# A change to a kernel

A Trainium2 kernel in raw Bass. Each change is traced through the code before it is run; then its result is given, and at the end why.

## The inputs

From the reference program:

~~~python
D_MODEL = 1024
BATCH = 1
SEQ = 256
DEPTH = 2
MEM_LEN = 256
EPS = 1e-6
N_A = DEPTH // 2
N_B = DEPTH - N_A
SSM_EXPAND = 2
D_INNER = SSM_EXPAND * D_MODEL
SSM_HEADDIM = 64
SSM_HEADS = D_INNER // SSM_HEADDIM
SSM_GROUPS = 4
SSM_HPG = SSM_HEADS // SSM_GROUPS
D_STATE = 128
D_CONV = 4
SSD_CHUNK = 256
CONV_DIM = D_INNER + 2 * SSM_GROUPS * D_STATE
IN_PROJ_DIM = D_INNER + CONV_DIM + SSM_HEADS
ATT_HEADS = 16
ATT_HEADDIM = D_MODEL // ATT_HEADS
MOBA_BLOCK = 256
MOBA_TOPK = 3
Q_CHUNK = 64
REL_BUCKETS = 32
REL_MAX_DIST = 128
MEM_HEADS = 4
MEM_HEADDIM = D_MODEL // MEM_HEADS
D_FF = -(-8 * D_MODEL // (3 * 256)) * 256
SEQ_ALIGN = 256
kernel_name = 'yoco_ssd_moba_hybrid'
_drawn_inputs = setup_inputs
def setup_inputs(seed: int = 0) -> dict:
    key = jax.random.key(seed)
    ks = jax.random.split(key, 32)
    f32 = jnp.float32
    D = D_MODEL
    def nrm(k, shape, fan_in):
        return jax.random.normal(k, shape, f32) * (fan_in ** -0.5)
    def gain(k, shape):
        return 1.0 + 0.05 * jax.random.normal(k, shape, f32)
    dt0 = jnp.exp(jax.random.uniform(ks[7], (N_A, SSM_HEADS), f32)
                  * (math.log(0.1) - math.log(0.001)) + math.log(0.001))
    dt0 = jnp.maximum(dt0, 1e-4)
    return {
        'x': jax.random.normal(ks[0], (BATCH, SEQ, D), f32),
        'mem': jax.random.normal(ks[1], (BATCH, MEM_LEN, D), f32),
        'mix_pre_g': gain(ks[2], (DEPTH, D)),
        'mix_post_g': gain(ks[3], (DEPTH, D)),
        'ssm_w_in': nrm(ks[4], (N_A, D, IN_PROJ_DIM), D),
        'ssm_conv_w': nrm(ks[5], (N_A, D_CONV, CONV_DIM), D_CONV),
        'ssm_conv_b': 0.01 * jax.random.normal(ks[6], (N_A, CONV_DIM), f32),
        'ssm_dt_bias': dt0 + jnp.log(-jnp.expm1(-dt0)),
        'ssm_a_log': jnp.log(jax.random.uniform(ks[8], (N_A, SSM_HEADS), f32, 1.0, 16.0)),
        'ssm_d': gain(ks[9], (N_A, SSM_HEADS)),
        'ssm_norm_g': gain(ks[10], (N_A, D_INNER)),
        'ssm_w_out': nrm(ks[11], (N_A, D_INNER, D), D_INNER),
        'kv_norm_g': gain(ks[12], (D,)),
        'w_kv': nrm(ks[13], (D, 2 * D), D),
        'moba_w_q': nrm(ks[14], (N_B, D, D), D),
        'moba_w_o': nrm(ks[15], (N_B, D, D), D),
        'rel_bias': 0.5 * jax.random.normal(ks[16], (REL_BUCKETS, ATT_HEADS), f32),
        'mem_norm_g': gain(ks[17], (D,)),
        'mem_pre_g': gain(ks[18], (DEPTH, D)),
        'mem_post_g': gain(ks[19], (DEPTH, D)),
        'mem_w_q': nrm(ks[20], (DEPTH, D, D), D),
        'mem_w_kv': nrm(ks[21], (DEPTH, D, 2 * D), D),
        'mem_w_o': nrm(ks[22], (DEPTH, D, D), D),
        'ffn_pre_g': gain(ks[23], (DEPTH, D)),
        'ffn_post_g': gain(ks[24], (DEPTH, D)),
        'ffn_w_gu': nrm(ks[25], (DEPTH, D, 2 * D_FF), D),
        'ffn_w_down': nrm(ks[26], (DEPTH, D_FF, D), D_FF),
    }
def setup_inputs(seed=0):
    import zlib
    import numpy as np
    out = dict(_drawn_inputs(seed))
    spreads = {}
    factors = {'ssm_conv_b': 4.614}
    for name, (base, spread) in spreads.items():
        noise = np.random.default_rng([zlib.crc32(name.encode()), seed]).standard_normal(out[name].shape)
        drawn = base * np.exp(spread * noise) if base else spread * noise
        out[name] = jnp.asarray(drawn.astype(out[name].dtype))
    for name, factor in factors.items():
        out[name] = (out[name] * factor).astype(out[name].dtype)
    return out
~~~

## The kernel

This version passes the check below. Parts that the changes do not touch are left out, as marked.

~~~python
import math
from contextlib import ExitStack
import concourse.bass as bass
from concourse import mybir
F32, F32R, BF16 = mybir.dt.float32, mybir.dt.float32r, mybir.dt.bfloat16
ALU = mybir.AluOpType
ACT = mybir.ActivationFunctionType
AX = mybir.AxisListType
P = 128
D = 1024
S = 256
ST = S // P
KD = D // P
EPS = 1e-6
DI = 2 * D
SSM_HEADS, SSM_GROUPS, NSTATE, HD = 32, 4, 128, 64
XT = DI // P
# ... lines 18 to 23 left out
AH = 16
MH = 4
BUCKETS, MAX_DIST = 32, 128
SLOTS = 4
UNIT = 2048
TC = UNIT // KD
MR = UNIT // D
# ... lines 31 to 45 left out
PIECES = [
    ("xbc", 0, 12), ("z", 0, 8), ("k0", 0, 4), ("v0", 0, 2), ("w_out", 0, 8), ("v0", 2, 2),
    ("q0", 0, 4), ("wo0", 0, 4), ("k1", 0, 2), ("gu0", 0, 22), ("down0", 0, 11), ("k1", 2, 2),
# ... lines 49 to 54 stand in the diff
for _name, _first, _count in PIECES:
    for _i in range(_first, _first + _count):
        U[(_name, _i)] = len(NAME_OF)
        NAME_OF.append((_name, _i))
NUNITS = len(NAME_OF)
# ... lines 60 to 65 left out
BANKED = [("params", 0), ("dt", 0)] + [n for n in NAME_OF if KIND[n[0]] != "M"]
V_OF = {n: v for v, n in enumerate(BANKED)}
FREED = []
# ... lines 69 to 78 left out
def program(nc, A, out):
    bias_rows = nc.dram_tensor("bias_rows", [AH, 3 * P], F32).ap()
# ... lines 81 to 105 left out
    with ExitStack() as ctx:
# ... lines 107 to 113 left out
        def sem(name):
            return ctx.enter_context(nc.semaphore(name))
        hi = place("w_hi", [P, SLOTS, UNIT], F32R)
        raw_at = at[0]
        raw = place("w_raw", [P, SLOTS, UNIT], F32)
        lo = place("w_lo", [P, SLOTS, UNIT], F32R, raw_at)
# ... lines 120 to 122 left out
        memT_hi = place("memT_hi", [P, KD, S], F32R)
        memT_lo = place("memT_lo", [P, KD, S], F32R)
        at_memK = at[0]
        memK = place("memK", [P, KD, S], F32)
        memV = place("memV", [P, ST, D], F32)
        post_row = place("post_row", [P, D], F32)
        pre_row = place("pre_row", [P, D], F32)
        ntmp = place("ntmp", [P, ST, D], F32)
# ... lines 131 to 133 left out
        stats = place("stats", [P, 6, 32], F32)
# ... lines 135 to 188 left out
        bank = ctx.enter_context(nc.psum_tensor("bank", [P, 8, 512], F32))
        msum = [bank[:, 4 + 2 * t:6 + 2 * t, :].rearrange("p b n -> p (b n)") for t in range(ST)]
        w_loaded = [sem(f"w_loaded{s}") for s in range(SLOTS)]
# ... lines 192 to 201 stand in the diff
        eps_made = sem("eps_made")
        stat_ready = sem("stat_ready")
        x_ready = sem("x_ready")
        u_ready = sem("u_ready")
        turned = sem("turned")
        turn_hi, turn_lo = sem("turn_hi"), sem("turn_lo")
        par_cleared = sem("par_cleared")
        par_turned = sem("par_turned")
        dtw_hi_done, dtw_lo_done, dt_mm = sem("dtw_hi_done"), sem("dtw_lo_done"), sem("dt_mm")
        dt_biased, dt_logged = sem("dt_biased"), sem("dt_logged")
        dt_ready, cum_mm, cum_hi, cum_ready = sem("dt_ready"), sem("cum_mm"), sem("cum_hi"), sem("cum_ready")
        brow_mm, brow_ready, brow_stored = sem("brow_mm"), sem("brow_ready"), sem("brow_stored")
        conv_first, conv_silu = sem("conv_first"), sem("conv_silu")
        cb_mm, cb_ready = sem("cb_mm"), sem("cb_ready")
        xtok_mm, xtok_ready = sem("xtok_mm"), sem("xtok_ready")
        row_mm, decay_ready, mt_ready = sem("row_mm"), sem("decay_ready"), sem("mt_ready")
        y_mm, y_ready, ysq_ready, ssq_mm, rs_ready = sem("y_mm"), sem("y_ready"), sem("ysq_ready"), sem("ssq_mm"), sem("rs_ready")
        yn_ready, y_hi_done, y_lo_done = sem("yn_ready"), sem("y_hi_done"), sem("y_lo_done")
        a_mm, a_neg, a_exp, a_norm = sem("a_mm"), sem("a_neg"), sem("a_exp"), sem("a_norm")
        a_turned, a_probT, a_out, a_hi, a_lo = sem("a_turned"), sem("a_probT"), sem("a_out"), sem("a_hi"), sem("a_lo")
        b_mm, b_neg, b_exp, b_norm = sem("b_mm"), sem("b_neg"), sem("b_exp"), sem("b_norm")
        b_turned, b_probT, b_out, b_hi, b_lo = sem("b_turned"), sem("b_probT"), sem("b_out"), sem("b_hi"), sem("b_lo")
        bias_loaded = sem("bias_loaded")
        h_hi, h_lo = sem("h_hi"), sem("h_lo")
        stored = sem("stored")
        class Own:
            def __init__(self, eng, s):
                self.eng, self.sem, self.n = eng, s, 0
            def mark(self, ins):
                ins.then_inc(self.sem, 1)
                self.n += 1
            def wait(self, i=0, per=0):
                self.eng.wait_ge(self.sem, self.n + i * per if per else self.n)
        TURN_GAIN = [A["mix_pre_g"][0], A["mem_norm_g"], A["mem_pre_g"][0], A["ffn_pre_g"][0],
                     A["mix_pre_g"][1], A["kv_norm_g"], A["mem_pre_g"][1], A["ffn_pre_g"][1]]
        POST_GAIN = [A["mix_post_g"][0], A["mem_post_g"][0], A["ffn_post_g"][0],
# ... lines 238 to 243 stand in the diff
            return bass.AP(row.tensor, row.offset, [[0, P]] + [list(d) for d in row.ap])
        block = ctx.enter_context(nc.Block())
        @block.sync
        def _(sp):
            def load(u, slot_out=None):
                name, i = NAME_OF[u]
                if u >= SLOTS:
                    sp.wait_ge(w_used, u - SLOTS + 1)
# ... lines 252 to 258 stand in the diff
            sp.dma_start(par_rows[0:CT, 1, :], A["ssm_conv_b"][0].rearrange("(c p) -> c p", p=P)).then_inc(par_loaded, 16)
            sp.dma_start(par_rows[G_ROW:G_ROW + XT, 1, :], A["ssm_norm_g"][0].rearrange("(c p) -> c p", p=P)).then_inc(par_loaded, 16)
            sp.dma_start(d_pair[D_ROW:D_ROW + XT, :], A["ssm_d"][0].rearrange("(c e) -> c e", e=2)).then_inc(par_loaded, 16)
# ... lines 262 to 267 stand in the diff
            pool.dma_start(pre_row[:], every_row(TURN_GAIN[0])).then_inc(pre_loaded, 16)
            pool.wait_ge(u_ready, 2)
            pool.dma_start(pre_row[:], every_row(TURN_GAIN[1])).then_inc(pre_loaded, 16)
            pool.dma_start(dt_row[:, 0, :], every_row(A["ssm_dt_bias"][0])).then_inc(rows_loaded, 16)
            pool.dma_start(dt_row[:, 1, :], every_row(A["ssm_a_log"][0])).then_inc(rows_loaded, 16)
            pool.dma_start(memV[:], mem_t).then_inc(mem_loaded, 16)
            pool.dma_start(hot[:], A["consts"][0:BUCKETS, C_HOT:C_END]).then_inc(rows_loaded, 16)
            pool.dma_start(relb[:], A["rel_bias"]).then_inc(rows_loaded, 16)
            pool.dma_start(post_row[:], every_row(POST_GAIN[0])).then_inc(post_loaded, 16)
            pool.wait_ge(brow_ready, 1)
            pool.dma_start(bias_rows, brows[:]).then_inc(brow_stored, 16)
            for n in range(6):
                turn = POST_TURN[n]
                if turn is not None:
                    pool.wait_ge(u_ready, 2 * turn)
                    pool.dma_start(pre_row[:], every_row(TURN_GAIN[turn])).then_inc(pre_loaded, 16)
                if n < 5:
                    pool.wait_ge(x_ready, 2 * n + 2)
                    pool.dma_start(post_row[:], every_row(POST_GAIN[n + 1])).then_inc(post_loaded, 16)
                if n == 2:
                    pool.wait_ge(w_used, last_unit("down0") + 1)
                    pool.wait_ge(brow_stored, 16)
                    for c0, c, base in ((0, S, 0), (S, P, P)):
                        src = bass.AP(bias_rows.tensor, base, [[1, P], [3 * P, AH], [1, c]])
# ... lines 292 to 301 stand in the diff
            tri_ones = const[:, C_TRI:C_TRI + S]
            def product(dst, passes, first, last):
                for n, (a, b) in enumerate(passes):
# ... lines 305 to 312 stand in the diff
                        ins = product(bank[:, b, c * S:(c + 1) * S],
# ... lines 314 to 321 stand in the diff
                        ins = product(bank[:, b, t * TC:(t + 1) * TC],
                                      [(ah, hi[:, slot, cols]), (ah, lo[:, slot, cols]), (al, hi[:, slot, cols])],
                                      k == 0, k == KD - 1)
                return ins
            def banked(name, i, act_hi, act_lo):
                u, v = U[(name, i)], V_OF[(name, i)]
                e, n = FREED[v - 2]
                pe.wait_ge(t_out[e], n)
                pe.wait_ge(w_lo_done, u + 1)
                f = t_unit if KIND[name] == "T" else v_unit
                f(u % SLOTS, v % 2, act_hi, act_lo).then_inc(w_used, 1)
# ... lines 333 to 338 stand in the diff
                    e, n = FREED[v]
                    pe.wait_ge(t_out[e], n)
                with pe.Fori(0, iters) as i:
                    for j in range(5):
                        if j:
                            e, n = free_of_slot(j, i)
                            pe.wait_ge(t_out[e], n)
                        if j < 4:
                            pe.wait_ge(w_lo_done, i * 4 + (u0 + j + 1))
# ... lines 348 to 375 stand in the diff
            pe.wait_ge(par_loaded, 80)
            pe.wait_ge(consts_made, 1)
# ... lines 378 to 383 left out
            for t in range(ST):
                for k in range(KD):
                    ah, al = actT_hi[:, k, t * P:(t + 1) * P], actT_lo[:, k, t * P:(t + 1) * P]
# ... lines 387 to 396 left out
            product(bank[0:SSM_HEADS, 3, P:S], [(adt[:, 1, :], tri_ones[:, 0:P])], False, True).then_inc(cum_mm, 1)
            turn(1)
            loop_t("z", 2, lambda j, i: ("act", i * 4 + j))
            pe.wait_ge(rows_loaded, 64)
            pe.wait_ge(cum_ready, 1)
# ... lines 402 to 408 stand in the diff
                    h = 2 * j + e
                    pe.wait_ge(mt_ready, h + 1)
# ... lines 411 to 419 left out
            def ssd_ssq(j):
# ... lines 421 to 423 left out
                product(bank[:, 7, 0:S], [(tri_ones[:, P:S], ycum[:, j % 2, :])], j % GT == 0, j % GT == GT - 1).then_inc(ssq_mm, 1)
            for j in range(XT + 2):
                if j < XT:
                    g = j // GT
                    if j % GT == 0:
# ... lines 429 to 434 left out
                        product(bank[:, 2, S:CAUS], [(Bt[:, P:S], Ct[:, P:S])], True, True).then_inc(cb_mm, 1)
# ... lines 436 to 442 left out
                    for e in range(2):
# ... lines 444 to 448 left out
                        for dst, l0, l1 in ((row[:, 0:S], 0, S), (row[:, S:CAUS], P, S)):
                            pe.matmul(dst, one, cumT_hi[:, l0:l1], start=True, stop=False, skip_group_check=True)
# ... lines 451 to 467 stand in the diff
                    e, n = FREED[V_OF[(f"{name}{layer}", 3)]]
                    pe.wait_ge(t_out[e], n)
# ... lines 470 to 509 left out
                m_part(f"down{layer}", hT_hi, hT_lo, lambda i: pe.wait_ge(h_lo, 11 * layer + i + 1))
            turn_done(2)
# ... lines 512 to 523 stand in the diff
            fill("v1", 0)
            turn_done(5)
# ... lines 526 to 529 left out
            pe.wait_ge(t_out[e], n)
            for s in range(pairs + 2):
# ... lines 532 to 548 left out
                if s >= 2:
# ... lines 550 to 553 left out
                    for a in range(2):
                        rows = slice(a * HD, (a + 1) * HD)
                        cols = slice((2 * p + a) * HD, (2 * p + a + 1) * HD)
                        pe.matmul(bank[rows, 2 + p % 2, 0:S], mV[:, 0, cols], scT[:, p % 2, a, 0:S], start=True, stop=False, skip_group_check=True)
                        ins = pe.matmul(bank[rows, 2 + p % 2, P:S], mV[:, 1, cols], scT[:, p % 2, a, S:CAUS], start=False, stop=True, skip_group_check=True)
# ... lines 559 to 566 stand in the diff
            m_part("wo1", actT_hi, actT_lo, lambda i: pe.wait_ge(a_lo, MH + i + 1))
            turn(7)
# ... lines 569 to 571 left out
        def _(act):
            own = Own(act, act_step)
            done = [0]
            def hi_unit(u, i=0, per=0):
                count = 16 * (u // SLOTS + 1)
                act.wait_ge(w_loaded[u % SLOTS], i * 16 + count if per else count)
                act.activation(hi[:, u % SLOTS, :], raw[:, u % SLOTS, :], ACT.Copy).then_inc(w_hi_done, 1)
            def hi_upto(u):
# ... lines 580 to 587 stand in the diff
                act.activation(stats[:, 2, c:c + 1], stats[:, 1, c:c + 1], ACT.Exp, scale=-0.5).then_inc(stat_ready, 1)
            def turn(k, dst):
                for t in range(ST):
                    for half in range(2):
                        act.wait_ge(turned, 4 * k + 2 * t + half + 1)
                        act.activation(dst[:, half * 4:half * 4 + 4, t * P:(t + 1) * P],
                                       bank[:, 4 + 2 * t + half, :].rearrange("p (q n) -> p q n", n=P),
                                       ACT.Copy).then_inc(turn_hi, 1)
            def tiles(b):
                return bank[:, b, :].rearrange("p (c n) -> p c n", n=S)
            def copy_out(name, i):
                u, v = U[(name, i)], V_OF[(name, i)]
                act.wait_ge(w_used, u + 1)
                src = tiles(v % 2)
                dst = {"mq": mqT, "mk": mkT, "mv": mV, "k0": memK, "k1": memK, "v0": memV, "v1": memV, "q0": qT, "q1": qT}[name]
                if name == "mq":
                    src = bank[:, v % 2, :].rearrange("p (c n) -> p c n", n=P)
                    dst = reversed_last(mqT[:].rearrange("p k (t n) -> p (k t) n", n=P)[:, 4 * i:4 * i + 4, :])
                elif KIND[name] == "V":
                    dst = dst[:, :, i * TC:(i + 1) * TC]
                else:
                    dst = dst[:, 2 * i:2 * i + 2, :]
                act.activation(dst, src, ACT.Copy).then_inc(t_out["act"], 1)
            def copies(name, *units):
                for i in units:
                    hi_upto(U[(name, i)] + 2)
                    copy_out(name, i)
            def m_part(name):
# ... lines 616 to 633 stand in the diff
            hi_upto(1)
            act.wait_ge(dt_mm, 1)
            act.activation(dtc[:, 0], bank[:, 1, 0:ST * SSM_HEADS].rearrange("p (t h) -> p t h", t=ST), ACT.Copy).then_inc(t_out["act"], 1)
# ... lines 637 to 639 left out
            own.mark(act.activation(dtc[:, 3], dtc[:, 2], ACT.Exp, scale=-1.0))
            own.wait()
            act.activation(dtc[:, 4], dtc[:, 3], ACT.Ln, bias=one_col)
# ... lines 643 to 649 stand in the diff
                act.activation(xbc[:, bass.ds(i * 8 + 2 * j, 2), :], conv_acc[:, j % 2], ACT.Silu).then_inc(conv_silu, 1)
            with act.Fori(0, 3) as i:
                for j in range(4):
# ... lines 653 to 655 left out
                    act.wait_ge(w_used, i * 4 + (j + 1))
# ... lines 657 to 665 left out
            with act.Fori(0, 2) as i:
                for j in range(4):
                    hi_unit(14 + j, i, 4)
                    act.wait_ge(w_used, i * 4 + (12 + j + 1))
# ... lines 670 to 676 stand in the diff
                    if j % GT == 0:
                        act.wait_ge(cb_mm, g + 1)
# ... lines 679 to 688 left out
                if 1 <= j <= XT:
# ... lines 690 to 692 left out
                    act.activation(ycum[:, (j - 1) % 2, :], z[:, j - 1, :], ACT.Square).then_inc(ysq_ready, 1)
                if j >= 2 and (j - 2) % GT == GT - 1 and j - 2 < XT:
                    act.wait_ge(ssq_mm, j - 1)
                    own.mark(act.activation(rs[:, 0, :], bank[:, 7, 0:S], ACT.Ln, bias=eps_col, scale=1.0 / (GT * P)))
                    own.wait()
                    act.activation(rs[:, 1, :], rs[:, 0, :], ACT.Exp, scale=-0.5).then_inc(rs_ready, 1)
                if j >= 3 and (j - 3) % GT == GT - 1:
# ... lines 700 to 714 stand in the diff
                        n, b = layer * MH + s, 4 + s % 2
                        act.wait_ge(a_neg, n + 1)
                        for t in range(ST):
                            col = 2 * s + t
                            ins = act.activation(prob[:, s % 2, t, :], bank[:, b, t * S:(t + 1) * S], ACT.Exp,
                                                 bias=mstat[:, 1, col:col + 1], scale=(D // MH) ** -0.5,
                                                 accum_out=mstat[:, 2, col:col + 1])
# ... lines 722 to 729 left out
            def feed_forward(layer):
                name = f"gu{layer}"
                u0, v0 = U[(name, 0)], V_OF[(name, 0)]
                a0, d0 = FREED[v0][1] - 1, FREED[v0 + 1][1] - 1
                act.preload_act_table_set("silu_and_others")
                def unit(j, i, per, tile):
                    hi_unit(u0 + 2 + j, i, per)
                    act.wait_ge(w_used, i * 4 + (u0 + j + 1) if per else u0 + j + 1)
                    if j % 2 == 0:
                        act.activation(gate[:, j // 2 % 2], tiles((v0 + j) % 2), ACT.Silu).then_inc(t_out["act"], 1)
                    else:
                        act.wait_ge(t_out["dve"], i * 2 + (d0 + j // 2 + 1) if per else d0 + j // 2 + 1)
# ... lines 742 to 745 left out
                for j in (20, 21):
                    unit(j, 0, 0, slice(FT - 2, FT))
                done[0] = u0 + 24
                m_part(f"down{layer}")
            copies("q0", 0, 1, 2, 3)
# ... lines 751 to 763 stand in the diff
            copies("mk", 0, 1, 2, 3)
            copies("mv", 0, 1, 2, 3)
            pairs = AH // 2
            for s in range(pairs + 2):
# ... lines 768 to 778 left out
                if s >= 2:
                    p = s - 2
                    act.wait_ge(b_out, p + 1)
                    src = reversed_last(bank[:, 2 + p % 2, 0:S].rearrange("p (t n) -> p t n", n=P))
                    act.activation(actT_hi[:, p, :].rearrange("p (t n) -> p t n", n=P), src, ACT.Copy).then_inc(b_hi, 1)
# ... lines 784 to 791 stand in the diff
            norms(4)
            turn(7, actT_hi)
            hi_upto(U[("gu1", 0)] + 1)
# ... lines 795 to 797 left out
        def _(dve):
            own = Own(dve, dve_step)
            done = [0]
            def lo_unit(u, i=0, per=0):
                dve.wait_ge(w_hi_done, i * 4 + (u + 1) if per else u + 1)
                s = u % SLOTS
                dve.tensor_tensor(lo[:, s, :], raw[:, s, :], hi[:, s, :].bitcast(F32), ALU.subtract).then_inc(w_lo_done, 1)
            def lo_upto(u):
                while done[0] <= min(u, NUNITS - 1):
                    lo_unit(done[0])
                    done[0] += 1
            def tiles(b):
                return bank[:, b, :].rearrange("p (c n) -> p c n", n=S)
            def inverse_rms(c):
                col = [stats[:, n, c:c + 1] for n in range(6)]
                dve.wait_ge(stat_ready, c + 1)
                own.mark(dve.tensor_scalar(col[3], col[0], 1.0 / D, EPS, ALU.mult, ALU.add))
                own.wait()
                own.mark(dve.scalar_tensor_tensor(out=col[4], in0=col[2], scalar=col[3], in1=col[2], op0=ALU.mult, op1=ALU.mult))
                own.wait()
                own.mark(dve.tensor_scalar(col[4], col[4], -0.5, 1.5, ALU.mult, ALU.add))
# ... lines 819 to 832 stand in the diff
                        dve.wait_ge(turn_hi, 4 * k + 2 * t + half + 1)
                        part = (slice(None), slice(half * 4, half * 4 + 4), slice(t * P, (t + 1) * P))
                        dve.tensor_tensor(dst_lo[part], bank[:, 4 + 2 * t + half, :].rearrange("p (q n) -> p q n", n=P),
                                          dst_hi[part].bitcast(F32), ALU.subtract).then_inc(turn_lo, 1)
            def m_part(name):
# ... lines 838 to 853 stand in the diff
            dve.memset(par_rows[:], 0.0).then_inc(par_cleared, 1)
            dve.memset(one_col, 1.0)
            dve.memset(eps_col, EPS).then_inc(eps_made, 1)
            own.mark(dve.memset(cumT_hi[:].bitcast(F32), 0.0))
# ... lines 858 to 860 left out
            dve.tensor_copy(id_bf[:], const[:, C_ID:C_ID + P])
            dve.tensor_copy(mask_bf[:], const[:, C_CAUS:C_CAUS + P])
# ... lines 863 to 869 stand in the diff
            dve.wait_ge(par_turned, 1)
            dve.tensor_copy(cw[:, 0:TAPS * CT], bank[:, 0, 0:TAPS * CT])
            dve.tensor_copy(cw[:, TAPS * CT:TAPS * CT + CT], bank[:, 0, P:P + CT])
            dve.tensor_copy(gT[:], bank[:, 0, P + G_ROW:P + G_ROW + XT])
            dve.tensor_copy(dT[:], bank[:, 0, P + D_ROW:P + D_ROW + XT]).then_inc(t_out["dve"], 1)
            lo_upto(1)
            dve.wait_ge(t_out["act"], 1)
# ... lines 877 to 890 left out
            own.mark(dve.tensor_tensor(dtc[:, 6], dtc[:, 6], dtc[:, 4], ALU.add))
            own.wait()
            own.mark(dve.scalar_tensor_tensor(out=dtc[:, 5], in0=dtc[:, 1], scalar=0.0, in1=dtc[:, 6], op0=ALU.max, op1=ALU.add))
# ... lines 894 to 900 stand in the diff
                for j in range(4):
                    lo_unit(2 + j, i, 4)
                    dve.wait_ge(conv_first, i * 4 + (j + 1))
                    for tap in (2, 1, 0):
# ... lines 905 to 907 left out
                        for c in range(2):
                            acc = conv_acc[:, j % 2, c, back:S]
                            ins = dve.scalar_tensor_tensor(out=acc, in0=tiles(j % 2)[:, c, 0:S - back],
# ... lines 911 to 914 left out
                        else:
                            ins.then_inc(t_out["dve"], 1)
# ... lines 917 to 925 left out
                for j in range(4):
                    lo_unit(14 + j, i, 4)
# ... lines 928 to 934 stand in the diff
                    g = j // GT
                    if j % GT == 0:
# ... lines 937 to 939 left out
                    for h in (2 * j, 2 * j + 1):
                        dve.wait_ge(decay_ready, h + 1)
                        for t, c0, c1 in ((0, 0, S), (1, S, CAUS)):
                            ins = dve.scalar_tensor_tensor(out=mt[:, h % 4, c0:c1], in0=decay[:, h % 2, c0:c1],
# ... lines 944 to 946 left out
                if 1 <= j <= XT:
# ... lines 948 to 952 left out
                    dve.tensor_tensor(z[:, c, :], z[:, c, :], xbc[:, c, :], ALU.mult).then_inc(y_ready, 1)
                if j >= 2 and (j - 2) % GT == GT - 1 and j - 2 < XT:
# ... lines 955 to 957 left out
                    for c in range(g * GT, (g + 1) * GT):
                        ins = dve.scalar_tensor_tensor(out=z[:, c, :], in0=z[:, c, :], scalar=gT[:, c:c + 1],
                                                       in1=rs[:, 1, :], op0=ALU.mult, op1=ALU.mult)
                    ins.then_inc(yn_ready, 1)
                if j >= 3 and (j - 3) % GT == GT - 1:
                    g = (j - 3) // GT
# ... lines 964 to 975 stand in the diff
                for s in range(MH + 2):
                    n = layer * MH + s
                    cols = slice(2 * s, 2 * s + 2)
                    if s < MH:
# ... lines 980 to 982 left out
                        dve.tensor_scalar(mstat[:, 1, cols], mstat[:, 0, cols], -scale, None, ALU.mult).then_inc(a_neg, 1)
# ... lines 984 to 995 left out
            def feed_forward(layer):
                name = f"gu{layer}"
                u0, v0 = U[(name, 0)], V_OF[(name, 0)]
                a0 = FREED[v0][1] - 1
                h0 = (FT // 2) * layer
                def unit(j, i, per, tile):
                    lo_unit(u0 + 2 + j, i, per)
                    if j % 2:
                        b = j // 2 % 2
                        dve.wait_ge(w_used, i * 4 + (u0 + j + 1) if per else u0 + j + 1)
                        dve.wait_ge(t_out["act"], i * 2 + (a0 + j // 2 + 1) if per else a0 + j // 2 + 1)
                        dve.tensor_tensor(hval[:, b], tiles((v0 + j) % 2), gate[:, b], ALU.mult).then_inc(t_out["dve"], 1)
# ... lines 1008 to 1016 left out
            fills("q0", 0, 1, 2, 3)
# ... lines 1018 to 1031 stand in the diff
            fills("mk", 0, 1, 2, 3)
            fills("mv", 0, 1, 2, 3)
            pairs = AH // 2
            for s in range(pairs + 2):
                cols = slice(4 * s, 4 * s + 4)
                if s < pairs:
# ... lines 1038 to 1046 left out
                    dve.tensor_scalar(bstat[:, 1, cols], bstat[:, 0, cols], -1.0, None, ALU.mult).then_inc(b_neg, 1)
                if s >= 2:
                    p = s - 2
                    dve.wait_ge(b_hi, p + 1)
                    src = reversed_last(bank[:, 2 + p % 2, 0:S].rearrange("p (t n) -> p t n", n=P))
                    dve.tensor_tensor(actT_lo[:, p, :].rearrange("p (t n) -> p t n", n=P), src,
                                      actT_hi[:, p, :].bitcast(F32).rearrange("p (t n) -> p t n", n=P), ALU.subtract).then_inc(b_lo, 1)
                if s < pairs:
# ... lines 1055 to 1057 left out
                    for seg, c0, c1 in ((0, 0, S), (2, S, CAUS)):
                        for a in range(2):
                            col = 4 * s + seg + a
                            ins = dve.tensor_scalar(sc[:, s % 2, a, c0:c1], sc[:, s % 2, a, c0:c1], bstat[:, 3, col:col + 1], None, ALU.mult)
                    ins.then_inc(b_norm, 1)
# ... lines 1063 to 1069 stand in the diff
            m_part("wo1")
            update(4)
            turn(7, actT_hi, actT_lo)
# ... lines 1073 to 1091 left out
def kernel(**inputs):
# ... lines 1093 to 1099 left out
    A = {}
    for name in _INS + ["consts"]:
        a = arrays[f"in_{name}_dram"]
        A[name] = nc.dram_tensor(f"in_{name}_dram", a.shape, _mybir.dt.from_np(a.dtype), kind="ExternalInput").ap()
# ... lines 1104 to 1107 left out
~~~

## The check

Each version is built for the chip and then run in the instruction-level simulator with its race detector on. The run must end, and the outputs must be finite and agree with the reference within bounds. A version can fail by a data race, a semaphore race, a deadlock, NaN or inf, wrong values, a read of memory that it has not written, or a refusal by the build. The simulator fills memory that was never written with NaN and refuses most reads of bytes that still belong to an earlier tile.

## Change 1, to the kernel above

~~~diff
--- before.py
+++ after.py
@@ -49,6 +49,8 @@
     ("mq", 0, 4), ("v1", 0, 1), ("mk", 0, 4), ("mv", 0, 4), ("v1", 1, 1), ("mo", 0, 4), ("v1", 2, 2),
     ("q1", 0, 4), ("wo1", 0, 4), ("gu1", 0, 22), ("down1", 0, 11),
 ]
+SSD_FILLS = {1: ("k0", 0, 0), 3: ("k0", 0, 1), 4: ("k0", 1, 0), 6: ("k0", 1, 1), 7: ("k0", 2, 0), 9: ("k0", 2, 1),
+             10: ("k0", 3, 0), 12: ("k0", 3, 1), 13: ("v0", 0, 0), 15: ("v0", 0, 1), 16: ("v0", 1, 0), 17: ("v0", 1, 1)}
 KIND = {name: kind for name, kind, _ in ORDER}
 U = {}
 NAME_OF = []
@@ -192,10 +194,11 @@
         w_hi_done = sem("w_hi_done")
         w_lo_done = sem("w_lo_done")
         w_used = sem("w_used")
+        m_half = sem("m_half")
         t_out = {"act": sem("t_out_act"), "dve": sem("t_out_dve")}
         act_step = sem("act_step")
         dve_step = sem("dve_step")
-        x_loaded, mem_loaded = sem("x_loaded"), sem("mem_loaded")
+        x_loaded, mem_loaded = [sem(f"x_loaded{t}") for t in range(ST)], sem("mem_loaded")
         par_loaded, const_loaded, rows_loaded = sem("par_loaded"), sem("const_loaded"), sem("rows_loaded")
         pre_loaded, post_loaded = sem("pre_loaded"), sem("post_loaded")
         consts_made = sem("consts_made")
@@ -238,6 +241,8 @@
                      A["mix_post_g"][1], A["mem_post_g"][1], A["ffn_post_g"][1]]
         POST_TURN = [2, 3, 4, 6, 7, None]
         M_OF_POST = ["w_out", "wo0", "down0", "mo", "wo1", "down1"]
+        def stat_col(n, t, after):
+            return 4 + 4 * n + (2 * t + after if POST_TURN[n] is not None else t)
         def last_unit(name):
             return max(u for (n, _), u in U.items() if n == name)
         def every_row(row):
@@ -252,7 +257,8 @@
                 src = unit_source(name, i)
                 dst = raw[:, u % SLOTS, :].rearrange("p (k n) -> p k n", n=src.shape[-1])
                 sp.dma_start(dst, src).then_inc(w_loaded[u % SLOTS], 16)
-            sp.dma_start(x[:], A["x"][0].rearrange("(t p) n -> p t n", p=P)).then_inc(x_loaded, 16)
+            for t in range(ST):
+                sp.dma_start(x[:, t, :], A["x"][0, t * P:(t + 1) * P, :]).then_inc(x_loaded[t], 16)
             sp.dma_start(const[:], A["consts"][:, 0:C_HOT]).then_inc(const_loaded, 16)
             sp.wait_ge(par_cleared, 1)
             sp.dma_start(par_rows[0:TAPS * CT, 0, :], A["ssm_conv_w"][0].rearrange("k (c p) -> (k c) p", p=P)).then_inc(par_loaded, 16)
@@ -262,6 +268,10 @@
             sp.dma_start(dtw[:], row_tiles(w_in, 0, KD, DI + CONV, SSM_HEADS)).then_inc(par_loaded, 16)
             for u in range(NUNITS):
                 load(u)
+            for t in range(ST):
+                sp.wait_ge(x_ready, 2 * len(POST_GAIN) - 1 + t)
+                sp.dma_start(out[0, t * P:(t + 1) * P, :], x[:, t, :]).then_inc(stored, 16)
+            sp.wait_ge(stored, 16 * ST)
         @block.gpsimd
         def _(pool):
             mem_t = A["mem"][0].rearrange("(t p) n -> p t n", p=P)
@@ -292,10 +302,6 @@
                         pool.dma_start(mbias[:, :, c0:c0 + c], src).then_inc(bias_loaded, 16)
                     pool.wait_ge(u_ready, 10)
                     pool.dma_start(pre_row[:], every_row(TURN_GAIN[5])).then_inc(pre_loaded, 16)
-            for t in range(ST):
-                pool.wait_ge(x_ready, 11 + t)
-                pool.dma_start(out[0, t * P:(t + 1) * P, :], x[:, t, :]).then_inc(stored, 16)
-            pool.wait_ge(stored, 16 * ST)
         @block.tensor
         def _(pe):
             ident = const[:, C_ID:C_ID + P]
@@ -305,8 +311,8 @@
                     ins = pe.matmul(dst, a, b, start=first and n == 0, stop=last and n == len(passes) - 1,
                                     skip_group_check=True)
                 return ins
-            def t_unit(slot, b, act_hi, act_lo):
-                for c in range(TC // P):
+            def t_unit(slot, b, act_hi, act_lo, halves=range(2)):
+                for c in halves:
                     for k in range(KD):
                         cols = slice(k * TC + c * P, k * TC + (c + 1) * P)
                         wh, wl = hi[:, slot, cols], lo[:, slot, cols]
@@ -314,8 +320,8 @@
                                       [(wh, act_hi[:, k, :]), (wh, act_lo[:, k, :]), (wl, act_hi[:, k, :])],
                                       k == 0, k == KD - 1)
                 return ins
-            def v_unit(slot, b, act_hi, act_lo):
-                for t in range(ST):
+            def v_unit(slot, b, act_hi, act_lo, halves=range(2)):
+                for t in halves:
                     for k in range(KD):
                         cols = slice(k * TC, (k + 1) * TC)
                         ah, al = act_hi[:, k, t * P:(t + 1) * P], act_lo[:, k, t * P:(t + 1) * P]
@@ -333,6 +339,16 @@
             def fill(name, *units):
                 for i in units:
                     banked(name, i, memT_hi, memT_lo)
+            def fill_half(name, i, half):
+                u, v = U[(name, i)], V_OF[(name, i)]
+                if half == 0:
+                    e, n = FREED[v - 2]
+                    pe.wait_ge(t_out[e], n)
+                    pe.wait_ge(w_lo_done, u + 1)
+                f = t_unit if KIND[name] == "T" else v_unit
+                ins = f(u % SLOTS, v % 2, memT_hi, memT_lo, [half])
+                if half:
+                    ins.then_inc(w_used, 1)
             def loop_t(name, iters, free_of_slot):
                 u0, v0 = U[(name, 0)], V_OF[(name, 0)]
                 for v in (v0 - 2, v0 - 1):
@@ -348,28 +364,38 @@
                             t_unit((u0 + j) % SLOTS, (v0 + j) % 2, actT_hi, actT_lo).then_inc(w_used, 1)
             def m_part(name, act_hi, act_lo, ready):
                 n = last_unit(name) - U[(name, 0)] + 1
-                for i in range(n):
+                steps = [(i, t) for i in range(n - 2) for t in range(ST)] + [(i, t) for t in range(ST) for i in (n - 2, n - 1)]
+                for i, t in steps:
                     u = U[(name, i)]
-                    ready(i)
-                    pe.wait_ge(w_lo_done, u + 1)
-                    for t in range(ST):
-                        for r in range(MR):
-                            k = i * MR + r
-                            ah, al = act_hi[:, k, t * P:(t + 1) * P], act_lo[:, k, t * P:(t + 1) * P]
-                            for half in range(2):
-                                cols = slice(r * D + half * 512, r * D + half * 512 + 512)
-                                wh, wl = hi[:, u % SLOTS, cols], lo[:, u % SLOTS, cols]
-                                ins = product(bank[:, 4 + 2 * t + half, :], [(ah, wh), (ah, wl), (al, wh)],
-                                              k == 0, k == n * MR - 1)
-                    ins.then_inc(w_used, 1)
-            def turn(k):
+                    if t == 0:
+                        ready(i)
+                        pe.wait_ge(w_lo_done, u + 1)
+                    for r in range(MR):
+                        k = i * MR + r
+                        ah, al = act_hi[:, k, t * P:(t + 1) * P], act_lo[:, k, t * P:(t + 1) * P]
+                        for half in range(2):
+                            cols = slice(r * D + half * 512, r * D + half * 512 + 512)
+                            wh, wl = hi[:, u % SLOTS, cols], lo[:, u % SLOTS, cols]
+                            ins = product(bank[:, 4 + 2 * t + half, :], [(ah, wh), (ah, wl), (al, wh)],
+                                          k == 0, k == n * MR - 1)
+                    if t == ST - 1:
+                        ins.then_inc(w_used, 1)
+                    elif i == n - 1:
+                        ins.then_inc(m_half, 1)
+            def turn(k, name=None, i=0):
+                if name:
+                    fill(name, i)
                 for t in range(ST):
+                    if name and t:
+                        fill_half(name, i + 1, 0)
                     pe.wait_ge(u_ready, 2 * k + t + 1)
                     for half in range(2):
                         for q in range(4):
                             c = (half * 4 + q) * P
                             ins = pe.transpose(bank[:, 4 + 2 * t + half, q * P:(q + 1) * P], ntmp[:, t, c:c + P], ident)
                         ins.then_inc(turned, 1)
+                if name:
+                    fill_half(name, i + 1, 1)
             def turn_done(k):
                 pe.wait_ge(turn_lo, 4 * k + 4)
             pe.wait_ge(const_loaded, 16)
@@ -402,7 +428,6 @@
             product(bank[0:AH, 2, 0:S], [(relb[:], hot[:])], True, True).then_inc(brow_mm, 1)
             turn_done(1)
             pe.wait_ge(conv_silu, CT // 2)
-            fills = {1: ("k0", 0), 4: ("k0", 1), 7: ("k0", 2), 10: ("k0", 3), 13: ("v0", 0)}
             def ssd_y(j):
                 g = j // GT
                 for e in range(2):
@@ -451,17 +476,17 @@
                             pe.matmul(dst, one, cumT_lo[:, l0:l1], start=False, stop=False, skip_group_check=True)
                             ins = pe.matmul(dst[:, 0:P], id_bf[:], mask_bf[:], start=False, stop=True, skip_group_check=True)
                         ins.then_inc(row_mm, 1)
+                    if j in SSD_FILLS:
+                        fill_half(*SSD_FILLS[j])
                 if 1 <= j <= XT:
                     ssd_y(j - 1)
                 if j >= 2:
                     ssd_ssq(j - 2)
-                if j in fills:
-                    fill(*fills[j])
-            fill("v0", 1)
+                if j >= XT and j in SSD_FILLS:
+                    fill_half(*SSD_FILLS[j])
             pe.wait_ge(rs_ready, SSM_GROUPS)
             m_part("w_out", y_hi, y_lo, lambda i: pe.wait_ge(y_lo_done, i * MR // GT + 1))
-            fill("v0", 2, 3)
-            turn(2)
+            turn(2, "v0", 2)
             def memory_attention(layer):
                 h0 = layer * MH
                 for name in ("q", "k", "v"):
@@ -512,12 +537,10 @@
             qkv("q0")
             memory_attention(0)
             m_part("wo0", actT_hi, actT_lo, lambda i: pe.wait_ge(a_lo, i + 1))
-            fill("k1", 0, 1)
-            turn(3)
+            turn(3, "k1", 0)
             turn_done(3)
             feed_forward(0)
-            fill("k1", 2, 3)
-            turn(4)
+            turn(4, "k1", 2)
             turn_done(4)
             qkv("mq")
             turn(5)
@@ -559,8 +582,7 @@
                     ins.then_inc(b_out, 1)
             fill("v1", 1)
             m_part("mo", actT_hi, actT_lo, lambda i: pe.wait_ge(b_lo, 2 * i + 2))
-            fill("v1", 2, 3)
-            turn(6)
+            turn(6, "v1", 2)
             turn_done(6)
             qkv("q1")
             memory_attention(1)
@@ -580,8 +602,8 @@
                 while done[0] <= min(u, NUNITS - 1):
                     hi_unit(done[0])
                     done[0] += 1
-            def statistic(c, src):
-                own.mark(act.activation(ntmp[:, c % 2, :], src, ACT.Square, accum_out=stats[:, 0, c:c + 1]))
+            def statistic(c, t, src):
+                own.mark(act.activation(ntmp[:, t, :], src, ACT.Square, accum_out=stats[:, 0, c:c + 1]))
                 own.wait()
                 own.mark(act.activation(stats[:, 1, c:c + 1], stats[:, 0, c:c + 1], ACT.Ln, bias=eps_col, scale=1.0 / D))
                 own.wait()
@@ -616,18 +638,23 @@
                 hi_upto(last_unit(name) + 2)
             def norms(n):
                 act.preload_act_table_set("natural_log_exp_and_others")
-                act.wait_ge(w_used, last_unit(M_OF_POST[n]) + 1)
+                last = last_unit(M_OF_POST[n])
                 for t in range(ST):
-                    statistic(4 + 4 * n + t, msum[t])
-                if POST_TURN[n] is not None:
-                    for t in range(ST):
+                    if t == 0:
+                        act.wait_ge(m_half, n + 1)
+                    else:
+                        act.wait_ge(w_used, last + 1)
+                    statistic(stat_col(n, t, 0), t, msum[t])
+                    if t:
+                        hi_upto(last + 3)
+                    if POST_TURN[n] is not None:
                         act.wait_ge(x_ready, 2 * n + t + 1)
-                        statistic(6 + 4 * n + t, x[:, t, :])
+                        statistic(stat_col(n, t, 1), t, x[:, t, :])
             act.preload_act_table_set("natural_log_exp_and_others")
             act.wait_ge(eps_made, 1)
-            act.wait_ge(x_loaded, 16)
             for t in range(ST):
-                statistic(t, x[:, t, :])
+                act.wait_ge(x_loaded[t], 16)
+                statistic(t, t, x[:, t, :])
             act.wait_ge(par_loaded, 80)
             act.activation(dtw_hi[:], dtw[:], ACT.Copy).then_inc(dtw_hi_done, 1)
             turn(0, actT_hi)
@@ -643,7 +670,7 @@
             act.activation(dt_row[:, 1, :], dt_row[:, 1, :], ACT.Exp).then_inc(dt_logged, 1)
             act.wait_ge(mem_loaded, 16)
             for t in range(ST):
-                statistic(2 + t, memV[:, t, :])
+                statistic(2 + t, t, memV[:, t, :])
             act.preload_act_table_set("silu_and_others")
             def silu_conv(i, j):
                 act.wait_ge(t_out["dve"], i * 4 + (j + 2))
@@ -670,7 +697,6 @@
                     act.activation(z[:, bass.ds(i * 8 + 2 * j, 2), :], tiles(j % 2), ACT.Silu).then_inc(t_out["act"], 1)
             done[0] = 22
             act.preload_act_table_set("natural_log_exp_and_others")
-            fills = {1: ("k0", 0), 4: ("k0", 1), 7: ("k0", 2), 10: ("k0", 3), 13: ("v0", 0)}
             for j in range(XT + 3):
                 if j < XT:
                     g = j // GT
@@ -700,15 +726,19 @@
                     g = (j - 3) // GT
                     act.wait_ge(yn_ready, g + 1)
                     act.activation(y_hi[:, g * GT:(g + 1) * GT, :], z[:, g * GT:(g + 1) * GT, :], ACT.Copy).then_inc(y_hi_done, 1)
-                if j in fills:
-                    if j == 1:
-                        act.wait_ge(brow_stored, 16)
-                    copies(fills[j][0], fills[j][1])
-            copies("v0", 1)
+                if j in SSD_FILLS:
+                    name, i, half = SSD_FILLS[j]
+                    if half == 0:
+                        hi_upto(U[(name, i)] + 2)
+                    else:
+                        if name == "k0" and i == 0:
+                            act.wait_ge(brow_stored, 16)
+                        copy_out(name, i)
             m_part("w_out")
             norms(0)
-            copies("v0", 2, 3)
+            copy_out("v0", 2)
             turn(2, actT_hi)
+            copy_out("v0", 3)
             def memory_attention(layer):
                 for s in range(MH + 2):
                     if s < MH:
@@ -751,13 +781,15 @@
             memory_attention(0)
             m_part("wo0")
             norms(1)
-            copies("k1", 0, 1)
+            copy_out("k1", 0)
             turn(3, actT_hi)
+            copy_out("k1", 1)
             hi_upto(U[("gu0", 0)] + 1)
             feed_forward(0)
             norms(2)
-            copies("k1", 2, 3)
+            copy_out("k1", 2)
             turn(4, actT_hi)
+            copy_out("k1", 3)
             copies("mq", 0, 1, 2, 3)
             turn(5, actT_hi)
             copies("v1", 0)
@@ -784,8 +816,9 @@
             copies("v1", 1)
             m_part("mo")
             norms(3)
-            copies("v1", 2, 3)
+            copy_out("v1", 2)
             turn(6, actT_hi)
+            copy_out("v1", 3)
             copies("q1", 0, 1, 2, 3)
             memory_attention(1)
             m_part("wo1")
@@ -819,14 +852,13 @@
                 own.wait()
                 own.mark(dve.tensor_tensor(col[5], col[2], col[4], ALU.mult))
                 own.wait()
-            def normalise(k, c, src, fresh=True):
-                for t in range(ST):
-                    if fresh:
-                        inverse_rms(c + t)
-                    if t == 0:
-                        dve.wait_ge(pre_loaded, 16 * (k + 1))
-                    dve.scalar_tensor_tensor(out=ntmp[:, t, :], in0=src[:, t, :], scalar=stats[:, 5, c + t:c + t + 1],
-                                             in1=pre_row[:], op0=ALU.mult, op1=ALU.mult).then_inc(u_ready, 1)
+            def normalise(k, c, t, src, fresh=True):
+                if fresh:
+                    inverse_rms(c)
+                if t == 0:
+                    dve.wait_ge(pre_loaded, 16 * (k + 1))
+                dve.scalar_tensor_tensor(out=ntmp[:, t, :], in0=src[:, t, :], scalar=stats[:, 5, c:c + 1],
+                                         in1=pre_row[:], op0=ALU.mult, op1=ALU.mult).then_inc(u_ready, 1)
             def turn(k, dst_hi, dst_lo):
                 for t in range(ST):
                     for half in range(2):
@@ -838,16 +870,18 @@
                 lo_upto(last_unit(name) + 2)
             def update(n):
                 for t in range(ST):
-                    inverse_rms(4 + 4 * n + t)
+                    c = stat_col(n, t, 0)
+                    inverse_rms(c)
                     if t == 0:
                         dve.wait_ge(post_loaded, 16 * (n + 1))
-                    c = 4 + 4 * n + t
                     own.mark(dve.scalar_tensor_tensor(out=ntmp[:, t, :], in0=msum[t], scalar=stats[:, 5, c:c + 1],
                                                       in1=post_row[:], op0=ALU.mult, op1=ALU.mult))
                     own.wait()
                     dve.tensor_tensor(x[:, t, :], x[:, t, :], ntmp[:, t, :], ALU.add).then_inc(x_ready, 1)
-                if POST_TURN[n] is not None:
-                    normalise(POST_TURN[n], 6 + 4 * n, x)
+                    if t:
+                        lo_upto(last_unit(M_OF_POST[n]) + 3)
+                    if POST_TURN[n] is not None:
+                        normalise(POST_TURN[n], stat_col(n, t, 1), t, x)
             def fills(name, *units):
                 for i in units:
                     lo_upto(U[(name, i)] + 2)
@@ -863,7 +897,8 @@
             dve.tensor_copy(id_r[:], const[:, C_ID:C_ID + SSM_HEADS])
             d_rows = slice(D_ROW, D_ROW + XT)
             dve.tensor_copy(par_rows[d_rows, 1, :].rearrange("c (e n) -> c e n", e=2), d_pair[d_rows, :].unsqueeze(2).broadcast_to([XT, 2, HD])).then_inc(consts_made, 1)
-            normalise(0, 0, x)
+            for t in range(ST):
+                normalise(0, t, t, x)
             dve.wait_ge(dtw_hi_done, 1)
             dve.tensor_tensor(dtw_lo[:], dtw[:], dtw_hi[:].bitcast(F32), ALU.subtract).then_inc(dtw_lo_done, 1)
             turn(0, actT_hi, actT_lo)
@@ -894,7 +929,8 @@
             own.wait()
             exp_a = dt_row[:, 1:2, :].broadcast_to([P, ST, SSM_HEADS])
             dve.scalar_tensor_tensor(out=dtc[:, 6], in0=dtc[:, 5], scalar=-1.0, in1=exp_a, op0=ALU.mult, op1=ALU.mult).then_inc(dt_ready, 1)
-            normalise(1, 2, memV)
+            for t in range(ST):
+                normalise(1, 2 + t, t, memV)
             with dve.Fori(0, 3) as i:
                 n0 = own.n
                 per = 8
@@ -928,7 +964,6 @@
             done[0] = 22
             dve.wait_ge(brow_mm, 1)
             dve.tensor_copy(brows[:, 0:S], bank[0:AH, 2, 0:S]).then_inc(brow_ready, 1)
-            ssd_fills = {1: ("k0", 0), 4: ("k0", 1), 7: ("k0", 2), 10: ("k0", 3), 13: ("v0", 0)}
             dve.wait_ge(t_out["act"], FREED[V_OF[("z", 7)]][1])
             for j in range(XT + 3):
                 if j < XT:
@@ -964,12 +999,10 @@
                     group = slice(g * GT, (g + 1) * GT)
                     dve.wait_ge(y_hi_done, g + 1)
                     dve.tensor_tensor(y_lo[:, group, :], z[:, group, :], y_hi[:, group, :].bitcast(F32), ALU.subtract).then_inc(y_lo_done, 1)
-                if j in ssd_fills:
-                    fills(ssd_fills[j][0], ssd_fills[j][1])
-            fills("v0", 1)
+                if j in SSD_FILLS and SSD_FILLS[j][2] == 0:
+                    fills(*SSD_FILLS[j][0:2])
             m_part("w_out")
             update(0)
-            fills("v0", 2, 3)
             turn(2, actT_hi, actT_lo)
             def memory_attention(layer):
                 scale = (D // MH) ** -0.5
@@ -1018,14 +1051,13 @@
             memory_attention(0)
             m_part("wo0")
             update(1)
-            fills("k1", 0, 1)
             turn(3, actT_hi, actT_lo)
             lo_upto(U[("gu0", 0)] + 1)
             feed_forward(0)
             update(2)
-            fills("k1", 2, 3)
             turn(4, actT_hi, actT_lo)
-            normalise(5, 14, x, fresh=False)
+            for t in range(ST):
+                normalise(5, stat_col(2, t, 1), t, x, fresh=False)
             fills("mq", 0, 1, 2, 3)
             turn(5, actT_hi, actT_lo)
             fills("v1", 0)
@@ -1063,7 +1095,6 @@
             fills("v1", 1)
             m_part("mo")
             update(3)
-            fills("v1", 2, 3)
             turn(6, actT_hi, actT_lo)
             fills("q1", 0, 1, 2, 3)
             memory_attention(1)
~~~

### Trace

1. The diff, in order.
- `SSD_FILLS` splits k0 and v0 (units 0 and 1) into half fills, PSUM banks 0/1.
- New `m_half`; `x_loaded` becomes one semaphore per t; `stat_col` renumbers the stats columns.
- SP loads x in two DMAs and takes over the two output stores from Pool.
- PE: `halves` arguments, `fill_half`, a reordered `m_part` (banks 4-7), and `turn(k, name, i)` with fills inside.
- ACT: `statistic` takes t, `norms` interleaves and adds `hi_upto(last + 3)`, copies move.
- DVE: `normalise` handles one t, `update` interleaves and adds `lo_upto(... + 3)`, several `fills` go.

2. Stats columns. n=0 gives `stat_col` 4, 5, 6, 7 for (t0 before, t0 after, t1 before, t1 after). ACT issues in that order, and `stat_ready >= c+1` matches. n=2 gives 12..15; `normalise(5, stat_col(2, t, 1), ...)` reads 13 and 15, both already inverted. n=5 gives 24 and 25, inside 32 columns. The numbering holds.

3. Can ACT's square scratch in `ntmp[:, t, :]` hit DVE's use? For t=0, DVE's update finishes with `x_ready`, ACT then writes the scratch and increments `stat_ready`, and DVE's `normalise` waits on that through `inverse_rms`. For t=1 the half is separate. The chain is closed by those waits.

4. `m_part` order for n=8 units: units 0..5 take both t, then (6,0), (7,0), (6,1), (7,1). `w_used` rises at (6,1) and (7,1), in unit order; `m_half` rises at (7,0). Unit 7 is the slowest to load and needs only unit 3 used. ACT reads banks 4,5 after `m_half` while PE writes 6,7. PE's transposes into 4,5 wait for `u_ready`, after DVE has read `msum[0]`. No bank is shared in flight.

5. SSD fills. `U[("k0",0)]` is 20. At j=1, `w_lo_done >= 21` is met by the z loop, which ends with 22. k0 unit 2 at j=7 needs 23, supplied by `lo_upto(22)` at j=1; its bank needs the k0 unit 0 copy, made by ACT at j=3. v0 unit 1 at j=16 needs 26, supplied by `lo_upto(25)` at j=10, and the k0 unit 3 copy at j=12. At j=17, ACT copies v0 unit 1 after PE's half, which follows `ssd_ssq(15)`. ACT passes `ssq_mm >= 16` first, so there is no cycle. The `brow_stored` wait stays ahead of the first memK copy.

6. Turns with fills. For w_out, last+1 and last+2 are v0 units 2 and 3, and last+3 is q0 unit 0. `fill_half("v0",3,0)` needs `w_lo_done >= last+3`, which `m_part`'s `lo_upto(last+2)` supplies. The k1 pairs (followed by gu0, mq) and the v1 pair (followed by q1) have the same shape. Copies keep their order, so the FREED counts stand.

7. Output stores: `2 * len(POST_GAIN) - 1 + t` is 11 and 12, the values Pool waited for. SP reaches them after every load. Closed.

8. Does `last + 3` always name a unit that nothing else converts? `PIECES` ends `("wo1", 0, 4), ("gu1", 0, 22), ("down1", 0, 11)`, with no pair between wo1 and gu1. With u0 = `U[("gu1",0)]`, last of wo1 is u0-1, and last+3 is u0+2, gu1 unit 2. ACT's `norms(4)` calls `hi_upto(u0+2)`, leaving `done[0]` at u0+3. `hi_upto(U[("gu1", 0)] + 1)` then does nothing. `feed_forward` does not consult `done`: `unit` begins `hi_unit(u0 + 2 + j, i, per)`. At j=0, i=0 that is u0+2 again. DVE does likewise: `update(4)` converts u0+2 through `lo_upto`, and `unit` calls `lo_unit(u0 + 2 + j, i, per)`. The call lines for layer 1 are left out, but gu1 has no other printed consumer. For gu0 last+3 is only u0, so layer 0 escapes.

9. Is a second conversion harmless? `raw` and `lo` share bytes (`place("w_lo", ..., raw_at)`). The first `lo_unit(u0+2)` replaced the raw weights in slot (u0+2)%4 with residuals. No reload intervenes, and `w_loaded` still satisfies the second `hi_unit`. That activation therefore copies the residual, or whatever DVE is writing, into `hi`, destroying the high part.

10. Are the two second conversions ordered? DVE's second `lo_unit(u0+2)` waits `w_hi_done >= u0+3`, already reached by ACT's first conversion. Before it, DVE's `turn(7)` waits for ACT's last `turn_hi`. ACT's second `hi_unit(u0+2)` follows that same last copy, with only a table preload and already met waits between. ACT then reads `raw[:, s, :]` and writes `hi[:, s, :]`; DVE reads `hi[:, s, :]` and writes `lo[:, s, :]`, the raw bytes. Nothing orders either pair. The DVE and ACT engines run independently, as the Trainium skill's architecture overview says, and unsynchronised access to one memory is a hazard.

11. Later trips: `w_hi_done` and `w_lo_done` stay one ahead. DVE's wait for u0+3 is `w_hi_done >= u0+4`, which the duplicate supplies, so the real conversion of u0+3 is also unordered. PE's `w_lo_done` waits are early by one too. The counts run ahead, so no wait starves and a hang is not indicated.

12. Weighing: the SSD halves, `m_part` and the turns close. The duplicate of gu1 unit 2 happens on every schedule. Wrong values would follow, but the unordered ACT and DVE accesses to one weight slot are met as they occur, before any output comparison. The forecast is a data race at the entry to `feed_forward(1)`.

Verdict before the run: it fails with a data race (chance of passing: 4 in 100).

### Result

The version read memory that it had not written, or went out of bounds.

~~~text
RuntimeError: Attempt to read data for sbuf tensor w_raw_50 (id: 7) accessed memory that's potentially conflicting with
  - w_lo_51 (line 115, 
~~~

## Trying a fix

Steps 8 to 10 found it: the refused read of `w_raw_50` is likely the second `hi_unit` of gu1 unit 2, whose bytes `w_lo_51` (the cut message's conflicting tensor) already holds. After wo1, both engines must stop at last+2; the other `+ 3` calls feed `done`-guarded conversions.

~~~diff
--- before.py
+++ after.py
@@ -647,5 +647,5 @@
                     statistic(stat_col(n, t, 0), t, msum[t])
                     if t:
-                        hi_upto(last + 3)
+                        hi_upto(last + (2 if M_OF_POST[n] == "wo1" else 3))
                     if POST_TURN[n] is not None:
                         act.wait_ge(x_ready, 2 * n + t + 1)
@@ -880,5 +880,5 @@
                     dve.tensor_tensor(x[:, t, :], x[:, t, :], ntmp[:, t, :], ALU.add).then_inc(x_ready, 1)
                     if t:
-                        lo_upto(last_unit(M_OF_POST[n]) + 3)
+                        lo_upto(last_unit(M_OF_POST[n]) + (2 if M_OF_POST[n] == "wo1" else 3))
                     if POST_TURN[n] is not None:
                         normalise(POST_TURN[n], stat_col(n, t, 1), t, x)
~~~

For wo1 both calls become no-ops, since `m_part` already converted last+2, which is gu1 unit 1. `feed_forward(1)` then converts gu1 unit 2 once, and `w_hi_done` and `w_lo_done` match the unit numbers again. For down1 the clamp to `NUNITS - 1` leaves nothing. No wait loses its supplier, because `m_part` already converted up to last+2 and `feed_forward(1)` itself converts from gu1 unit 2 on. What remains is a fault in left-out lines that the first stop hid. Chance of passing: 88 in 100.

The patched version passed the check.

The pass confirms that the two `+ 3` bounds, as applied after wo1, were the fault. It does not show which instruction made the refused read, which the try rightly leaves at "likely", and the patched version was not run on a chip. The patch cures the fault and gives up one unit of early conversion after wo1. A mend in `feed_forward`, skipping the unit already converted, might have kept it, but was not tried. The call `feed_forward(1)` and the head of the loop around `unit` are left out, so that unit 2 comes first there is inferred from the printed body. Neither hunk was tested alone.

## Why change 1 failed

The deciding rule is the check's own refusal to read bytes that belong to another tile; step 9 names the shared bytes. Before the change, `m_part("wo1")` stopped both engines at last+2, which is gu1 unit 1, just short of where `feed_forward` starts. A chip would be harmed too (not run): by the code, residuals, or what DVE has since written over them, would be copied over the high part of gu1 unit 2's weights.

The trace in hindsight. Steps 8 and 9 reached the cause; step 12 ranked its effects wrongly. It said the unordered accesses "are met as they occur, before any output comparison", weighing the race only against wrong values. The check's rule on bytes held by another tile was never weighed, although step 9 had just established such a read.

The printed order decides it. In `update(4)`, `lo_upto` stands before `normalise` for t=1, which increments `u_ready`. PE's transposes wait for that, and ACT's `turn(7, actT_hi)` waits for `turned`. DVE's first `lo` write is thus ordered before ACT's second `hi_unit(u0+2)`, so the read of overwritten raw bytes occurs on every schedule. The race of step 10 needs both second conversions, and whichever comes first already reads overwritten `raw` bytes. The race is real by the code but no run shows it, and the patched version removes it with the duplicate.

Step 4's "the slowest to load" rests on no printed line.

To carry over. When a prefetch bound grows in a kernel whose loops convert fixed unit numbers, check at every call site that no unit is converted twice. If an in-place conversion repeats, test the ordered read of the overwritten alias before ranking a race.
